# A change to a kernel

A Trainium2 kernel in Tile. Each change is traced through the code before it is run; then its result is given, and at the end why.

## The reference

~~~python
import jax, jax.numpy as jnp
from jax import lax
import numpy as np
D_MODEL = 1024
BATCH = 1
SEQ = 1024
DEPTH = 1
N_META = 16
ATTN_HEADS = 8
HEAD_DIM = D_MODEL // 16
D_ATTN = ATTN_HEADS * HEAD_DIM
CONV_GROUPS = 8
D_CONV = D_MODEL // 2
CONV_WIDTH = 3
D_MIX = D_ATTN + D_CONV
Q_BLOCK = 128
EPS = 1e-6
SPLIT_SIZES = (D_ATTN, D_ATTN, D_ATTN, ATTN_HEADS, D_ATTN, D_CONV, D_CONV, D_CONV, D_CONV)
D_IN = sum(SPLIT_SIZES)
SPLIT_POINTS = tuple(int(s) for s in np.cumsum(SPLIT_SIZES)[:-1])
kernel_name = "hymba_fox_shortconv_hybrid"
def _rmsnorm(x, g):
    xf = x.astype(jnp.float32)
    y = xf * lax.rsqrt(jnp.mean(xf * xf, axis=-1, keepdims=True) + EPS)
    return (y * g.astype(jnp.float32)).astype(x.dtype)
def _group_rmsnorm(y, g, n_groups):
    lead = y.shape[:-1]
    c = y.shape[-1]
    yf = y.astype(jnp.float32).reshape(lead + (n_groups, c // n_groups))
    yf = yf * lax.rsqrt(jnp.mean(yf * yf, axis=-1, keepdims=True) + EPS)
    return (yf.reshape(lead + (c,)) * g.astype(jnp.float32)).astype(y.dtype)
def _fox_attention(q, k, v, cum_logf):
    b, l, h, dh = q.shape
    scale = dh ** -0.5
    key_pos = jnp.arange(l)
    c_keys = jnp.transpose(cum_logf, (0, 2, 1))
    def block(args):
        q_blk, c_blk, t_blk = args
        s = jnp.einsum('bqhd,bkhd->bhqk', q_blk, k,
                       preferred_element_type=jnp.float32) * scale
        s = s + jnp.transpose(c_blk, (0, 2, 1))[..., :, None] - c_keys[:, :, None, :]
        s = jnp.where(key_pos[None, :] <= t_blk[:, None], s, -jnp.inf)
        p = jax.nn.softmax(s, axis=-1)
        return jnp.einsum('bhqk,bkhd->bqhd', p.astype(v.dtype), v)
    out_meta = block((q[:, :N_META], cum_logf[:, :N_META], key_pos[:N_META]))
    n_blk = (l - N_META) // Q_BLOCK
    q_r = jnp.transpose(q[:, N_META:].reshape(b, n_blk, Q_BLOCK, h, dh), (1, 0, 2, 3, 4))
    c_r = jnp.transpose(cum_logf[:, N_META:].reshape(b, n_blk, Q_BLOCK, h), (1, 0, 2, 3))
    t_r = key_pos[N_META:].reshape(n_blk, Q_BLOCK)
    out_r = lax.map(block, (q_r, c_r, t_r))
    out_r = jnp.transpose(out_r, (1, 0, 2, 3, 4)).reshape(b, l - N_META, h, dh)
    return jnp.concatenate([out_meta, out_r], axis=1)
def _causal_depthwise_conv(x, w):
    c = x.shape[-1]
    return lax.conv_general_dilated(
        x, w.reshape(CONV_WIDTH, 1, c).astype(x.dtype),
        window_strides=(1,), padding=[(CONV_WIDTH - 1, 0)],
        dimension_numbers=('NWC', 'WIO', 'NWC'), feature_group_count=c)
def _hybrid_layer(h, norm_g, w_in, b_f, conv_w, attn_norm_g, conv_norm_g, w_out):
    b, l, _ = h.shape
    u = _rmsnorm(h, norm_g)
    proj = jnp.einsum('bld,de->ble', u, w_in)
    q, k, v, f_logit, z_attn, gate_b, gate_c, xc, z_conv = jnp.split(proj, SPLIT_POINTS, axis=-1)
    log_f = jax.nn.log_sigmoid(f_logit.astype(jnp.float32) + b_f.astype(jnp.float32))
    cum_logf = jnp.cumsum(log_f, axis=1)
    shp = (b, l, ATTN_HEADS, HEAD_DIM)
    attn = _fox_attention(q.reshape(shp), k.reshape(shp), v.reshape(shp), cum_logf)
    y_attn = _group_rmsnorm(attn.reshape(b, l, D_ATTN), attn_norm_g, ATTN_HEADS) * jax.nn.silu(z_attn)
    conv = _causal_depthwise_conv(gate_c * xc, conv_w)
    y_conv = _group_rmsnorm(gate_b * conv, conv_norm_g, CONV_GROUPS) * jax.nn.silu(z_conv)
    mix = jnp.concatenate([y_attn, y_conv], axis=-1)
    return h + jnp.einsum('ble,ed->bld', mix, w_out)
def setup_inputs(seed: int = 0) -> dict:
    key = jax.random.key(seed)
    ks = jax.random.split(key, 10)
    f32 = jnp.float32
    x = jax.random.normal(ks[0], (BATCH, SEQ, D_MODEL), f32)
    meta = jax.random.normal(ks[1], (N_META, D_MODEL), f32)
    norm_g = 1.0 + 0.02 * jax.random.normal(ks[2], (DEPTH, D_MODEL), f32)
    w_in = jax.random.normal(ks[3], (DEPTH, D_MODEL, D_IN), f32) * D_MODEL ** -0.5
    b_f = jax.random.uniform(ks[4], (DEPTH, ATTN_HEADS), f32, minval=1.0, maxval=5.0)
    conv_w = jax.random.normal(ks[5], (DEPTH, CONV_WIDTH, D_CONV), f32) * CONV_WIDTH ** -0.5
    attn_norm_g = 1.0 + 0.02 * jax.random.normal(ks[6], (DEPTH, D_ATTN), f32)
    conv_norm_g = 1.0 + 0.02 * jax.random.normal(ks[7], (DEPTH, D_CONV), f32)
    w_out = jax.random.normal(ks[8], (DEPTH, D_MIX, D_MODEL), f32) * D_MIX ** -0.5
    final_norm_g = 1.0 + 0.02 * jax.random.normal(ks[9], (D_MODEL,), f32)
    return {"x": x, "meta": meta, "norm_g": norm_g, "w_in": w_in, "b_f": b_f,
            "conv_w": conv_w, "attn_norm_g": attn_norm_g, "conv_norm_g": conv_norm_g,
            "w_out": w_out, "final_norm_g": final_norm_g}
def reference(x, meta, norm_g, w_in, b_f, conv_w, attn_norm_g, conv_norm_g, w_out, final_norm_g):
    b = x.shape[0]
    meta_b = jnp.broadcast_to(meta.astype(x.dtype)[None], (b, N_META, x.shape[-1]))
    h = jnp.concatenate([meta_b, x], axis=1)
    for layer in range(DEPTH):
        h = _hybrid_layer(h, norm_g[layer], w_in[layer], b_f[layer], conv_w[layer],
                          attn_norm_g[layer], conv_norm_g[layer], w_out[layer])
    return _rmsnorm(h[:, N_META:], final_norm_g)
_drawn_inputs = setup_inputs
def setup_inputs(seed=0):
    import zlib
    import numpy as np
    out = dict(_drawn_inputs(seed))
    spreads = {}
    factors = {'norm_g': 2.755, 'attn_norm_g': 7.539, 'conv_norm_g': 8.0, 'final_norm_g': 2.846}
    for name, (base, spread) in spreads.items():
        noise = np.random.default_rng([zlib.crc32(name.encode()), seed]).standard_normal(out[name].shape)
        drawn = base * np.exp(spread * noise) if base else spread * noise
        out[name] = __import__('jax').numpy.asarray(drawn.astype(out[name].dtype))
    for name, factor in factors.items():
        out[name] = (out[name] * factor).astype(out[name].dtype)
    return out
~~~

## The kernel

This version passes the check below. Parts that the changes do not touch are left out, as marked.

~~~python
from contextlib import ExitStack
import concourse.bass as bass
import concourse.tile as tile
from concourse import mybir
from concourse.masks import make_identity
from concourse._compat import with_exitstack
F32 = mybir.dt.float32
BF16 = mybir.dt.bfloat16
F32R = mybir.dt.float32r
AF = mybir.ActivationFunctionType
ALU = mybir.AluOpType
AX = mybir.AxisListType
PSUM = bass.MemoryType.PSUM
DRAM = bass.MemoryType.DRAM
P = 128
L = 1040
NM = 16
S = 1024
D = 1024
KT = 8
HEADS = 8
DH = 64
EPS = 1e-6
NEG = -1.0e30
KCH = ((0, 348), (348, 346), (694, 346))
CCH = ((14, 342), (356, 342), (698, 342))
QCH = ((NM, 512), (NM + 512, 512))
SCH = tuple(tuple((a, b - a) for a, b in zip(e, e[1:])) for e in (
    (0, 144), (0, 272), (0, 400), (0, 264, 528), (0, 328, 656), (0, 392, 784), (0, 456, 912), (0, 346, 692, 1040)))
@with_exitstack
def hybrid_kernel(ctx, tc, hT, h, w_q, w_vf, w_m, w_o, gn, bf, cw, ga, gc, gf, out):
    nc = tc.nc
    R_SIDE = "right"
    TABLES = "natural_log_exp_and_others"
    def f(ap):
        return ap.bitcast(F32)
    def tables():
        tc.keep_in_program_order(nc.scalar.preload_act_table_set(TABLES))
    const = ctx.enter_context(tc.tile_pool(name="const", bufs=1))
    dram = ctx.enter_context(tc.tile_pool(name="dram", bufs=1, space=DRAM))
    gnt = const.tile([P, KT], F32, name="gnt")
    tc.keep_in_program_order(nc.scalar.dma_start(gnt, gn))
    tables()
    qd = [dram.tile([2, P, S], F32, name=f"qd{i}") for i in range(4)]
    kd = [dram.tile([2, P, L], F32, name=f"kd{i}") for i in range(4)]
    vd = dram.tile([HEADS, P, 9 * P], F32, name="vd")
    cd = dram.tile([2, HEADS, 9 * P], F32, name="cd")
    yd = [dram.tile([P, S], F32, name=f"yd{i}") for i in range(8)]
    ident = const.tile([P, P], F32, name="ident")
    make_identity(nc, ident)
    blk = const.tile([P, P], F32R, name="blk")
    MASKW = 456
    maskn = const.tile([P, MASKW], F32, name="maskn")
    nc.gpsimd.memset(maskn, 0.0)
    nc.gpsimd.affine_select(out=maskn, in_=maskn, pattern=[[-1, MASKW]], compare_op=ALU.is_ge,
                            fill=NEG, base=MASKW - P, channel_multiplier=1)
    epst = const.tile([P, 1], F32, name="epst")
    nc.vector.memset(epst, EPS)
    bft = const.tile([P, HEADS], F32, name="bft")
    cwt = const.tile([P, 4, 3], F32, name="cwt")
    gat = const.tile([P, 4], F32, name="gat")
    gct = const.tile([P, 4], F32, name="gct")
    rtok = const.tile([P, 9], F32, name="rtok")
    rbc = const.tile([P, L], F32, name="rbc")
    r2bc = const.tile([P, L], F32, name="r2bc")
    def rsqrt_small(pool, v, r, tag):
        n = v.shape[-1]
        t = pool.tile([P, n], F32, name=f"{tag}t")
        nc.scalar.activation(t, v, AF.Ln, scale=2.0 ** -40)
        nc.scalar.activation(t, t, AF.Exp, scale=-0.5)
        u = pool.tile([P, n], F32, name=f"{tag}u")
        w = pool.tile([P, n], F32, name=f"{tag}w")
        nc.vector.tensor_scalar_mul(w, v, -0.5 * 2.0 ** -60)
        nc.vector.tensor_mul(u, t, w)
        nc.vector.tensor_mul(u, u, t)
        nc.vector.scalar_tensor_tensor(r, u, 1.5 * 2.0 ** -20, t, ALU.add, ALU.mult)
    def behind(ins):
        tc.keep_in_program_order(ins)
    FIN = (4, 12)
    FIN3 = (8, 1)
    SPLIT_AT = 0
    def after(ins, name):
        tc.add_manual_dep(ins.ins, name, mybir.DependencyInfo(
            mybir.DependencyClass.NoSync, mybir.DependencyReason.SCHED_ONLY), reason="pace")
    out_marks = []
    def pinned(ins):
        tc.keep_in_program_order(ins)
    def hi_pool(hi, src):
        nc.gpsimd.tensor_scalar(hi, src, 1.0, 1.0, ALU.mult, ALU.mult)
    def lo_vec(lo, src, hi):
        nc.vector.tensor_tensor(lo, src, f(hi), ALU.subtract)
    xctx = ExitStack()
    xpool = xctx.enter_context(tc.tile_pool(name="xpool", bufs=1, side=R_SIDE))
    wp = xctx.enter_context(tc.tile_pool(name="wp", bufs=2, side=R_SIDE))
    xhi, xlo = [], []
    for k in range(KT):
        xhi.append(xpool.tile([P, L], F32R, name=f"xhi{k}"))
        xlo.append(xpool.tile([P, L], F32R, name=f"xlo{k}"))
# ... lines 99 to 102 left out
    def load_w(m):
        staged[m] = wp.tile([P, KT, P], F32, name="wm", bufs=1)
        ins = nc.sync.dma_start(staged[m], w_m[m].rearrange("p (k c) -> p k c", k=KT))
        if m < 4:
            behind(ins)
    def split_w(m):
        ws = staged.pop(m)
        whi = wp.tile([P, KT, P], F32R, name="wmhi")
        wlo = wp.tile([P, KT, P], F32R, name="wmlo")
        hi_pool(whi, ws)
        lo_vec(wlo, ws, whi)
        ready[m] = whi, wlo
    def block_steps(m, chunks, psum, done):
        at = order.index(m)
        nxt = order[at + 1] if at + 1 < len(order) else None
        steps = []
# ... lines 119 to 140 left out
        return steps
    def run(steps):
        for _, s in steps:
            s()
    with ExitStack() as ca:
        ps1 = ca.enter_context(tc.tile_pool(name="ps1", bufs=7, space=PSUM))
        psx = ca.enter_context(tc.tile_pool(name="psx", bufs=1, space=PSUM))
        psum1 = lambda: ps1.tile([P, 512], F32, name="ps")
        kp = ca.enter_context(tc.tile_pool(name="kp", bufs=2))
        qk = ca.enter_context(tc.tile_pool(name="qk", bufs=1))
        st = ca.enter_context(tc.tile_pool(name="st", bufs=2))
        sm = ca.enter_context(tc.tile_pool(name="sm", bufs=1))
        ones = sm.tile([P, P], F32, name="ones")
        nc.gpsimd.memset(ones, 1.0)
        tri = sm.tile([P, P], F32, name="tri")
        nc.gpsimd.affine_select(out=tri, in_=ones, pattern=[[1, P]], compare_op=ALU.is_ge,
                                fill=0.0, base=0, channel_multiplier=-1)
        blk32 = sm.tile([P, P], F32, name="blk32")
# ... lines 159 to 162 left out
        zero = sm.tile([P, 512], BF16, name="zero")
        nc.vector.memset(zero, 0.0)
        pw = psx.tile([P, 512], F32, name="px")
        for i in range(8):
            nc.tensor.matmul(pw, zero[:, :P], zero, start=True, stop=True)
        psq = [[(psx if (m, c) == (3, 1) else ps1).tile([P, 512], F32, name="px" if (m, c) == (3, 1) else "ps")
                for c in range(2)] for m in range(4)]
        with ExitStack() as c1:
            wq = c1.enter_context(tc.tile_pool(name="wq", bufs=3))
            for k in range(KT):
                ws = wq.tile([P, 512], F32, name="ws")
                xs = wq.tile([P, L], F32, name="xs")
                whi = wq.tile([P, 512], F32R, name="wqhi")
                wlo = wq.tile([P, 512], F32R, name="wqlo")
# ... lines 177 to 198 left out
            qraw = [[qk.tile([P, 512], F32, name=f"qraw{m}{c}") for c in range(2)] for m in range(4)]
# ... lines 200 to 202 left out
            ss = sm.tile([P, 9], F32, name="ss")
            nc.vector.memset(ss, 1.0)
            for j in range(9):
                n = P if j < 8 else NM
                ht = st.tile([P, D], F32, name="ht")
# ... lines 208 to 211 left out
        for b in range(3):
            pr = psx.tile([P, 512], F32, name="px")
# ... lines 214 to 220 left out
        wv = ca.enter_context(tc.tile_pool(name="wv", bufs=1))
        vhi = [wv.tile([P, 520], F32R, name=f"wvhi{k}") for k in range(KT)]
        vlo = [wv.tile([P, 520], F32R, name=f"wvlo{k}") for k in range(KT)]
        def k_done(m):
            kf = kp.tile([P, L], F32, name="kf")
            kh = kp.tile([P, L], F32R, name="kh")
            kl = kp.tile([P, L], F32R, name="kl")
            def done(c, ps):
                t0, w = KCH[c]
                cs = slice(t0, t0 + w)
                nc.vector.tensor_mul(kf[:, cs], ps[:, :w], rbc[:, cs])
                nc.scalar.copy(kh[:, cs], kf[:, cs])
                lo_vec(kl[:, cs], kf[:, cs], kh[:, cs])
                if c == 2:
                    nc.sync.dma_start(kd[m][0], f(kh))
                    nc.sync.dma_start(kd[m][1], f(kl))
            return done
        k0 = block_steps(0, KCH, psum1, k_done(0))
        run(k0[:1])
        for k in range(KT):
            ws = st.tile([P, 520], F32, name="wvs")
# ... lines 242 to 246 left out
        for m in range(4):
            for c in range(2):
# ... lines 249 to 251 left out
                qh = st.tile([P, 512], F32R, name="qh")
                ql = st.tile([P, 512], F32R, name="ql")
# ... lines 254 to 257 left out
        fl = wv.tile([P, 9, HEADS], F32, name="fl")
        nc.gpsimd.memset(fl, 0.0)
        xend = st.tile([P, D], F32R, name="ht")[:, 0:KT * 48].rearrange("p (k c) -> p k c", k=KT)
# ... lines 261 to 265 left out
        for j in (0, 1, 2, 3, 5, 6, 7, 4, 8):
# ... lines 267 to 276 left out
            if n < P:
                both = st.tile([P, D], F32, name="ht")
# ... lines 279 to 284 left out
            vt = vts[j] = st.tile([P, HEADS, DH], F32, name="vt")
# ... lines 286 to 294 left out
            vv = st.tile([P, HEADS, 2, DH], F32R, name="vv")
# ... lines 296 to 299 left out
        lf = wv.tile([P, 9, HEADS], F32, name="lf")
        ab = wv.tile([P, 9, HEADS], F32, name="ab")
        acc = wv.tile([P, 9, HEADS], F32, name="acc")
        nc.scalar.activation(ab, fl, AF.Abs)
        nc.scalar.activation(ab, ab, AF.Exp, scale=-1.0)
        nc.scalar.activation(ab, ab, AF.Ln, bias=1.0)
        nc.vector.scalar_tensor_tensor(lf, fl, 0.0, ab, ALU.min, ALU.subtract)
        nc.vector.memset(acc[:, 0, :], 0.0)
        for j in range(1, 9):
            nc.vector.tensor_add(acc[:, j, :], acc[:, j - 1, :], lf[:, j - 1, :])
        run(block_steps(2, KCH, psum1, k_done(2)))
        pc = psx.tile([P, 512], F32, name="px")
        pcv = pc[:, :72].rearrange("p (h j) -> p h j", h=HEADS)
        nc.tensor.matmul(pcv, tri, lf.rearrange("p j h -> p h j"), start=True, stop=False)
        nc.tensor.matmul(pcv, ones, acc.rearrange("p j h -> p h j"), start=False, stop=True)
        cn = wv.tile([P, 72], F32, name="cn")
        nc.vector.tensor_scalar_mul(cn, pc[:, :72], -1.0)
        half = block_steps(3, KCH, psum1, k_done(3))
        run(half[:8])
        pt = psx.tile([P, 512], F32, name="px")
        nc.tensor.transpose(pt[:72, :P], cn, ident)
        ct = wv.tile([72, P], F32, name="ct")
        nc.vector.tensor_copy(ct, pt[:72, :P])
        ch = wv.tile([72, P], F32R, name="ch")
        cl = wv.tile([72, P], F32R, name="cl")
        nc.scalar.copy(ch, ct)
        lo_vec(cl, ct, ch)
        nc.sync.dma_start(cd[0].rearrange("h (j p) -> (h j) p", p=P), f(ch))
        nc.sync.dma_start(cd[1].rearrange("h (j p) -> (h j) p", p=P), f(cl))
        run(half[8:])
    own = ctx.enter_context(tc.tile_pool(name="own", bufs=1, reuse_waits="tile"))
    cp = ExitStack()
    pj = ctx.enter_context(tc.tile_pool(name="pj", bufs=2, space=PSUM, reuse_waits="tile"))
    psn = cp.enter_context(tc.tile_pool(name="psn", bufs=3, space=PSUM, reuse_waits="tile"))
    pst = cp.enter_context(tc.tile_pool(name="pst", bufs=2, space=PSUM, reuse_waits="tile"))
    pso = cp.enter_context(tc.tile_pool(name="pso", bufs=1, space=PSUM, reuse_waits="tile"))
    stk = ctx.enter_context(tc.tile_pool(name="stk", bufs=2, reuse_waits="tile"))
    pnp = cp.enter_context(tc.tile_pool(name="pnp", bufs=1, reuse_waits="tile"))
    pp = cp.enter_context(tc.tile_pool(name="pp", bufs=3, reuse_waits="tile"))
    cv_ = xctx.enter_context(tc.tile_pool(name="cv", bufs=1, side=R_SIDE, reuse_waits="tile"))
    psumj = lambda: pj.tile([P, 512], F32, name="pj")
    NORM_LAG = 6.1
    norms, open_norm, written = [], [], []
    def norm(y, g, z, res):
        nc.scalar.activation(res, y, AF.Square)
        sh = own.tile([P, 512], F32R, name="gsh")
        sl = own.tile([P, 512], F32R, name="gsl")
        nc.scalar.copy(sh, res)
        lo_vec(sl, res, sh)
        def rest():
            pm = (outs["psm"].tile([P, 512], F32, name="pm") if "psm" in outs else psumj())
            pinned(nc.tensor.matmul(pm, blk, sh, start=True, stop=False))
            pinned(nc.tensor.matmul(pm, blk, sl, start=False, stop=True))
            nc.scalar.activation(res, pm, AF.Ln, bias=epst[:, 0:1])
            nc.scalar.activation(res, res, AF.Exp, scale=-0.5)
            nc.vector.tensor_mul(res, res, y)
            nc.vector.scalar_tensor_tensor(res, res, g, z, ALU.mult, ALU.mult)
        return rest
    def tick(x):
        if open_norm:
            open_norm[1] -= x
            if open_norm[1] <= 0.0:
                open_norm[0]()
                open_norm.clear()
        elif norms:
            open_norm.extend((norms.pop(0)(), NORM_LAG))
    def silu(z):
        a = own.tile([P, 512], F32, name="otmp")
        nc.scalar.activation(a, z, AF.Abs)
        nc.scalar.activation(a, a, AF.Exp, scale=-1.0)
        nc.scalar.activation(a, a, AF.Ln, bias=1.0)
        nc.vector.scalar_tensor_tensor(a, z, 0.0, a, ALU.min, ALU.subtract)
        nc.scalar.activation(a, a, AF.Exp)
        nc.vector.tensor_mul(z, z, a)
    zsil, heads, outs, gated, soon = {}, {}, {}, set(), []
    filler = []
    late = []
    for i in range(4):
        box = {}
        def c_done(c, ps, box=box):
            if c == 0:
                box["cx"] = cv_.tile([P, 1026], F32, name="cx")
            t0, w = CCH[c]
            nc.vector.tensor_mul(box["cx"][:, t0 - 14:t0 - 14 + w], ps[:, :w], r2bc[:, t0:t0 + w])
        def x_done(c, ps, box=box, i=i):
            cx = box["cx"]
            t0, w = CCH[c]
            sl = slice(t0 - 14, t0 - 14 + w)
            nc.vector.tensor_mul(cx[:, sl], ps[:, :w], cx[:, sl])
            if c == 2:
                cv = box["cv"] = cv_.tile([P, S], F32, name="cv")
                nc.gpsimd.tensor_scalar(cv, cx[:, 2:1026], cwt[:, i, 2:3], 1.0, ALU.mult, ALU.mult)
                nc.vector.scalar_tensor_tensor(cv, cx[:, 1:1025], cwt[:, i, 1:2], cv, ALU.mult, ALU.add)
                nc.vector.scalar_tensor_tensor(cv, cx[:, 0:1024], cwt[:, i, 0:1], cv, ALU.mult, ALU.add)
                nc.vector.tensor_mul(cv, cv, rbc[:, NM:L])
        def b_done(c, ps, box=box):
            cs = slice(512 * c, 512 * c + 512)
            nc.vector.tensor_mul(box["cv"][:, cs], ps, box["cv"][:, cs])
        def zc_done(c, ps, box=box):
            if c == 0:
                box["zc"] = cv_.tile([P, S], F32, name="zc")
            nc.vector.tensor_mul(box["zc"][:, 512 * c:512 * c + 512], ps, rbc[:, NM + 512 * c:NM + 512 * c + 512])
            silu(box["zc"][:, 512 * c:512 * c + 512])
        def z_done(c, ps, box=box, i=i):
            if c == 0:
                zsil[i] = own.tile([P, S], F32, name="zs", bufs=2)
            nc.vector.tensor_mul(zsil[i][:, 512 * c:512 * c + 512], ps, rbc[:, NM + 512 * c:NM + 512 * c + 512])
            silu(zsil[i][:, 512 * c:512 * c + 512])
            if c == 1:
                gated.add(len(gated))
                finish_soon()
        def fin(c, box=box, i=i):
            cs = slice(512 * c, 512 * c + 512)
            def go():
                y = own.tile([P, 512], F32, name="gy", bufs=2)
                rest = norm(box["cv"][:, cs], gct[:, i:i + 1], box["zc"][:, cs], y)
                def end():
                    rest()
                    nc.sync.dma_start(yd[4 + i][:, cs], y)
                    written.append(4 + i)
                return end
            norms.insert(0, go)
        mine = block_steps(4 + 4 * i, CCH, psumj, c_done)
        for at, s in late:
            mine[at:at] = [(0.0, s)]
        gate = block_steps(20 + i, QCH, psumj, z_done)
        last = block_steps(6 + 4 * i, QCH, psumj, b_done)
# ... lines 427 to 435 left out
    ORDER = (4, 5, 6, 0, 1, 2, 7, 3)
    whi, wlo, mhi, mlo = {}, {}, {}, {}
    wanted, rooms, done = [], [], []
    def room(what):
        name = ("q1", "k1", "q2", "k2")[len(rooms) % 4]
        rooms.append(what)
        return f(stk.tile([P, S if name[0] == "q" else L], F32R, name=name)[:, 0:S])
    def room_v():
        return stk.tile([P, 9, P], F32R, name="v2")[:, 0:8, :].rearrange("p j x -> p (j x)")
    def fetch():
        for what in list(wanted):
            if len(rooms) >= 8 and rooms[-8] not in done:
                return
            kind, i = what
            if kind == "y" and written.count(i) < 2:
                continue
            wanted.remove(what)
            loaded[what] = room(what)
            nc.sync.dma_start(loaded[what], w_o[i * P:(i + 1) * P, :] if kind == "w" else
                              yd[i] if kind == "y" else h[NM + i * P:NM + (i + 1) * P, :])
    loaded = {}
    def out_tiles(pool, e, *parts):
        for d, name in parts:
            d[e] = pool.tile([P, D], F32R, name=f"{name}{e}")
    def load_out(e):
        w, y = loaded["w", e], loaded["y", e]
        for ins in (nc.scalar.copy(whi[e], w), nc.scalar.copy(mhi[e], y)):
            if out_marks:
                after(ins, out_marks[-1])
        nc.gpsimd.tensor_tensor(wlo[e], w, f(whi[e]), ALU.subtract)
        lo_vec(mlo[e], y, mhi[e])
        done.extend((("w", e), ("y", e)))
        fetch()
    S_AT = ((0.0, 0.5), (0.0, 0.425), (0.0, 0.37))
    T_AT = (0.065, 0.08)
    V_END = 0.975
    V_LAG = 3
    WAIT = (0, 0.375, 3.3)
    SOON = 0.2
    HEAD = 15.75
    LEFT = 2.75
    FAST = 0.5
    pn = [pnp.tile([P, (j + 1) * P + 32], F32, name=f"pn{j}") for j in range(8)]
    nmx, smx = [], []
    for c in range(2):
        nmx.append(pnp.tile([P, 4, 3], F32, name=f"nmx{c}"))
        smx.append(pnp.tile([P, 4, 3], F32, name=f"smx{c}"))
        nc.gpsimd.memset(nmx[c], -NEG)
        nc.gpsimd.memset(smx[c], 0.0)
    def load_head(hd):
        m, e = divmod(hd, 2)
        es = slice(DH * e, DH * e + DH)
        q1 = stk.tile([P, S], F32R, name="q1")
        q2 = stk.tile([P, S], F32R, name="q2")
        k1 = stk.tile([P, L], F32R, name="k1")
        k2 = stk.tile([P, L], F32R, name="k2")
        v2 = stk.tile([P, 9, P], F32R, name="v2")
        nc.gpsimd.memset(f(q2[DH:DH + 2, :]), 1.0)
        nc.sync.dma_start(f(q1[0:DH]), qd[m][0, es, :])
        nc.sync.dma_start(f(k1[0:DH]), kd[m][0, es, :])
        nc.sync.dma_start(f(q1[DH:P]), qd[m][1, es, :])
        nc.sync.dma_start(f(k1[DH:P]), kd[m][0, es, :])
        nc.sync.dma_start(f(q2[0:DH]), qd[m][0, es, :])
        nc.sync.dma_start(f(k2[0:DH]), kd[m][1, es, :])
        nc.sync.dma_start(f(k2[DH:DH + 2, :]), cd[:, hd, 0:L])
        nc.sync.dma_start(f(v2).rearrange("p j x -> p (j x)"), vd[hd])
        heads[hd] = q1, q2, k1, k2, v2
    load_head(0)
    def s_step(hd, j, i):
        q1, q2, k1, k2, _ = heads[hd]
        c = j // 4
        k0, w = SCH[j][i]
        last = i == len(SCH[j]) - 1
        qs, ks = slice(j * P, j * P + P), slice(k0, k0 + w)
        ps = psn.tile([P, 512], F32, name="pn")
        pinned(nc.tensor.matmul(ps[:, :w], q1[:, qs], k1[:, ks], start=True, stop=False))
        pinned(nc.tensor.matmul(ps[:, :w], q2[:DH + 2, qs], k2[:DH + 2, ks], start=False, stop=True))
        at = (slice(None), j % 4, slice(i, i + 1))
        if last:
            nc.vector.tensor_tensor_reduce(ps[:, :w], ps[:, :w], maskn[:, MASKW - w:], op0=ALU.add, op1=ALU.min,
                                           scale=-1.0, scalar=-NEG, accum_out=nmx[c][at])
        else:
            nc.vector.tensor_reduce(nmx[c][at], ps[:, :w], AX.X, ALU.max, negate=True)
        nc.scalar.activation(pn[j][:, ks], ps[:, :w], AF.Exp, bias=nmx[c][at], scale=-1.0 if last else 1.0,
                             accum_out=smx[c][at])
    def s_end(c):
        mx = pnp.tile([P, 4], F32, name="mx")
        nc.vector.tensor_reduce(mx, nmx[c], AX.X, ALU.min)
        e = pnp.tile([P, 4, 3], F32, name="e")
        nc.gpsimd.tensor_tensor(e, mx.unsqueeze(2).broadcast_to([P, 4, 3]), nmx[c], ALU.subtract)
        nc.scalar.activation(e, e, AF.Exp)
        t = pnp.tile([P, 4, 3], F32, name="t")
        nc.gpsimd.tensor_mul(t, e, smx[c])
        s = pnp.tile([P, 4], F32, name="s")
        nc.gpsimd.tensor_add(s, t[:, :, 0], t[:, :, 1])
        nc.gpsimd.tensor_add(s, s, t[:, :, 2])
        nc.vector.reciprocal(s, s)
        fc = pnp.tile([P, 4, 3], F32, name="fc", bufs=2)
        nc.gpsimd.tensor_mul(fc, e, s.unsqueeze(2).broadcast_to([P, 4, 3]))
        for i in range(3):
            for j in range(4 * c, 4 * c + 4):
                if i < len(SCH[j]):
                    k0, w = SCH[j][i]
                    nc.gpsimd.tensor_scalar(pn[j][:, k0:k0 + w], pn[j][:, k0:k0 + w], fc[:, j % 4, i:i + 1], 1.0,
                                            ALU.mult, ALU.mult)
    def t_step(c, kt, box):
        ks = slice(kt * P, kt * P + P)
        at = max(0, kt - 4 * c) * P
        pt = pst.tile([P, 512], F32, name="pt")
        for j in range(4 * c + 3, max(4 * c, kt) - 1, -1):
            q0 = (j - 4 * c) * P
            pinned(nc.tensor.transpose(pt[:, q0:q0 + P], pn[j][:, ks], ident))
        if kt > 4 * c:
            at -= 32
            corner = slice(at, at + 32)
            nc.vector.memset(pt[:, corner], 0.0)
            at0 = 64 if kt == 4 and c == 0 else 0
            nc.vector.transpose(pt[at0:at0 + 32, corner], pn[kt - 1][96:P, kt * P:kt * P + 32])
        ph = pp.tile([P, 512], F32R, name="ph")
        pl = pp.tile([P, 512], F32R, name="pl")
        nc.scalar.copy(ph[:, at:], pt[:, at:])
        if kt < 4 * c + 4:
            lo_vec(pl[:, at:], pt[:, at:], ph[:, at:])
            box[kt] = at, kt, (ph, pl)
        else:
            lo_vec(ph[at0 + 32:at0 + 64, at:], pt[at0:at0 + 32, at:], ph[at0:at0 + 32, at:])
            box[kt] = at, 8, (ph,)
    def v_step(hd, c, kt, box):
        at, vk, parts = box.pop(kt)
        v2 = heads[hd][4]
        if kt == 0:
            box["po"] = pso.tile([P, 512], F32, name="po")
        po = box["po"]
        for i, t in enumerate(parts):
            pinned(nc.tensor.matmul(po[:, at:], v2[:, vk, :], t[:, at:], start=(kt == 0 and i == 0),
                                    stop=(kt == 4 * c + 4 and i == len(parts) - 1)))
    def fold(hd, c, box):
        m, e = divmod(hd, 2)
        if (m, "o") not in outs:
            outs[m, "o"] = own.tile([P, S], F32, name="o", bufs=2)
        o = outs[m, "o"]
        po = box["po"]
        a, b = (slice(0, DH), slice(DH, P)) if e == 0 else (slice(DH, P), slice(0, DH))
        tmp = own.tile([P, 512], F32, name="otmp")
        nc.scalar.copy(tmp[a], po[b])
        nc.vector.tensor_tensor(o[a, 512 * c:512 * c + 512], po[a], tmp[a], ALU.add)
    def attn_finish(m, c):
        cs = slice(512 * c, 512 * c + 512)
        def go():
            y = own.tile([P, 512], F32, name="gy", bufs=2)
            rest = norm(outs[m, "o"][:, cs], gat[:, m:m + 1], zsil[m][:, cs], y)
            def end():
                rest()
                nc.sync.dma_start(yd[m][:, cs], y)
                written.append(m)
            return end
        norms.append(go)
    def finish_soon(m=None, c=None):
        if m is not None:
            soon.append((m, c))
        while soon and soon[0][0] in gated:
            attn_finish(*soon.pop(0))
    for j in range(8):
        nc.gpsimd.memset(pn[j][:, (j + 1) * P + NM:], 0.0)
    def spread(steps, todo, lo, hi):
        whole = sum(x for x, _ in todo) or 1.0
        at = 0.0
        for x, s in todo:
            steps.append((lo + (hi - lo) * (at + x / 2) / whole, x, s))
            at += x
    stages = []
    for g in range(-1, 2 * HEADS):
        steps = []
        if g >= 0 and g % 2 == 0 and g // 2 + 1 < HEADS:
            steps.append((0.0, 0.0, lambda hd=g // 2 + 1: load_head(hd)))
        if g + 1 < 2 * HEADS:
            hd, c = (g + 1) // 2, g % 2
            todo = [(2 * SCH[j][i][1] / 2400.0, lambda hd=hd, j=j, i=i: s_step(hd, j, i))
                    for j in range(4 * c, 4 * c + 4) for i in range(len(SCH[j]))]
            lo, hi = S_AT[g % 2 if g >= 0 else 2]
            spread(steps, todo, lo, hi)
            steps.append((hi, WAIT[g % 2 if g >= 0 else 2], lambda c=c: s_end(c)))
        if g >= 0:
            hd, c = g // 2, 1 - g % 2
            box = {}
            tv = []
            nk = 4 * c + 5
            for kt in range(nk + V_LAG):
                if kt < nk:
                    w = 512 - max(0, (kt - 4 * c) * P - 32)
                    tv.append((w / 1200.0, lambda c=c, kt=kt, box=box: t_step(c, kt, box)))
                if kt >= V_LAG:
                    w = 512 - max(0, (kt - V_LAG - 4 * c) * P - 32)
                    tv.append((w / 1200.0, lambda hd=hd, c=c, kt=kt - V_LAG, box=box: v_step(hd, c, kt, box)))
            spread(steps, tv, T_AT[c], V_END)
            steps.append((0.99, 0.0, lambda hd=hd, c=c, box=box: fold(hd, c, box)))
            if g > 0 and (g - 1) % 4 >= 2:
                steps.append((0.05, SOON, lambda m=(g - 1) // 4, c=g % 2: finish_soon(m, c)))
        stages.append([(x, s) for _, x, s in sorted(steps, key=lambda t: t[0])])
    def weave(main, units, head, left):
        rest = sum(x for x, _ in main)
        more = sum(x for x, _ in units) - left
        owed = head
        for x, s in [(0.0, lambda: None)] + main:
            owed += x * more / max(rest, 0.1)
            rest -= x
            s()
            tick(x)
            while units and owed > 0.0:
                y, u = units.pop(0)
                u()
                tick(y)
# ... lines 648 to 652 left out
    finish_soon(3, 0)
    cp.close()
    mixa = ctx.enter_context(tc.tile_pool(name="mixa", bufs=1, reuse_waits="tile"))
    st = ctx.enter_context(tc.tile_pool(name="st6", bufs=3, reuse_waits="tile"))
    ps6 = ctx.enter_context(tc.tile_pool(name="ps6", bufs=5, space=PSUM, reuse_waits="tile"))
    outs["psm"] = ctx.enter_context(tc.tile_pool(name="psm", bufs=1, space=PSUM, reuse_waits="tile"))
    cells = [(t, c, 512) for t in range(7) for c in (0, 512)] + [(7, 0, 512), (7, 512, 256), (7, 768, 256)]
    AHEAD = 7
    s2s, held = {}, {}
    def open_cell(n):
        if n % 7 < 2:
            held[n] = psumj()
        else:
            held[n] = ps6.tile([P, 512], F32, name="p6")
    def out_mm(n, es):
        t, c0, w = cells[n]
        tt, cs = slice(t * P, t * P + P), slice(c0, c0 + w)
        for e in es:
            for i, (a, b) in enumerate(((mhi[e], whi[e]), (mhi[e], wlo[e]), (mlo[e], whi[e]))):
                ins = nc.tensor.matmul(held[n][:, :w], a[:, tt], b[:, cs], start=(e == ORDER[0] and i == 0),
                                       stop=(e == ORDER[-1] and i == 2))
                if n < AHEAD:
                    pinned(ins)
        return ins.ins.name
    def finish(n):
        t, c0, w = cells[n]
        ps, hh = held.pop(n), loaded["h", t]
        at, of = (c0 > 0) + (c0 > 512), 2 if t < 7 else 3
        if at == 0:
            s2s[t] = epst
        cs = slice(c0, c0 + w)
        nc.vector.tensor_add(hh[:, cs], ps[:, :w], hh[:, cs])
        sq = own.tile([P, 512], F32, name="gy", bufs=2)
        s2 = st.tile([P, 1], F32, name="s2")
        nc.scalar.activation(sq[:, :w], hh[:, cs], AF.Square, accum_out=s2)
        s1 = st.tile([P, 1], F32, name="s1", bufs=6)
# ... lines 689 to 693 left out
        r1 = st.tile([P, 1], F32, name="r1")
# ... lines 695 to 716 left out
    for i, e in enumerate(ORDER):
        if i == 2:
            xctx.close()
            wo = ctx.enter_context(tc.tile_pool(name="wo", bufs=1, side=R_SIDE, reuse_waits="tile"))
# ... lines 721 to 724 left out
        for k, n in enumerate(ring):
# ... lines 726 to 728 left out
            if k == 0:
                out_marks.append(name)
                if 2 <= i < 7:
                    if ORDER[i + 1] == 2:
                        mhi[2] = own.tile([P, S], F32, name="zs", bufs=2).bitcast(F32R)
                        mlo[2] = own.tile([P, S], F32, name="o", bufs=2).bitcast(F32R)
# ... lines 735 to 743 left out
_COLS = {"q": 0, "k": 512, "v": 1024, "f": 1536, "z": 1544, "b": 2056, "c": 2568, "x": 3080, "zc": 3592}
def kernel(x, meta, norm_g, w_in, b_f, conv_w, attn_norm_g, conv_norm_g, w_out, final_norm_g):
    import numpy as np
    import concourse.bacc as bacc
    from concourse.bass_utils import run_bass_kernel_spmd
    def a(v):
        return np.asarray(v)
# ... lines 751 to 756 left out
    w_m = np.stack([w[:, c:c + P].reshape(KT, P, P).transpose(1, 0, 2).reshape(P, KT * P) for c in blocks])
    cols = lambda v: np.ascontiguousarray(v.reshape(-1, P).T)
    arrays = {
        "hT": h.T.reshape(KT, P, L).transpose(1, 0, 2),
# ... lines 761 to 769 left out
        "gc": cols(a(conv_norm_g)[0]),
        "gf": a(final_norm_g)[None, :],
    }
    nc = bacc.Bacc("TRN2", target_bir_lowering=False, num_devices=1)
    feed, args = {}, []
    for name, v in arrays.items():
        v = np.ascontiguousarray(v)
        feed[f"in_{name}"] = v
        args.append(nc.dram_tensor(f"in_{name}", v.shape, mybir.dt.from_np(v.dtype), kind="ExternalInput").ap())
    args.append(nc.dram_tensor("out_0", (S, D), F32, kind="ExternalOutput").ap())
    with tile.TileContext(nc, schedule_with_timeline_sim=True) as tc:
        hybrid_kernel(tc, *args)
    r = run_bass_kernel_spmd(nc, [feed], core_ids=[0])
    return r.results[0]["out_0"].reshape(1, S, D)
~~~

## The check

Each version is built for the chip and then run in the instruction-level simulator with its race detector on. The run must end, and the outputs must be finite and agree with the reference within bounds. A version can fail by a data race, a semaphore race, a deadlock, NaN or inf, wrong values, a read of memory that it has not written, or a refusal by the build. The simulator fills memory that was never written with NaN and refuses most reads of bytes that still belong to an earlier tile. Tile gives a tile its slot at its first write; tiles of one tag take their slots in the order in which the code first writes them, while other ready work may be reordered; a deadlock over slots is found when the kernel is built.

## Change 1, to the kernel above

~~~diff
--- before.py
+++ after.py
@@ -45,6 +45,7 @@
     kd = [dram.tile([2, P, L], F32, name=f"kd{i}") for i in range(4)]
     vd = dram.tile([HEADS, P, 9 * P], F32, name="vd")
     cd = dram.tile([2, HEADS, 9 * P], F32, name="cd")
+    md = [dram.tile([8, P], F32, name=f"md{i}") for i in range(2 * HEADS)]
     yd = [dram.tile([P, S], F32, name=f"yd{i}") for i in range(8)]
     ident = const.tile([P, P], F32, name="ident")
     make_identity(nc, ident)
@@ -330,27 +331,42 @@
     own = ctx.enter_context(tc.tile_pool(name="own", bufs=1, reuse_waits="tile"))
     cp = ExitStack()
     pj = ctx.enter_context(tc.tile_pool(name="pj", bufs=2, space=PSUM, reuse_waits="tile"))
-    psn = cp.enter_context(tc.tile_pool(name="psn", bufs=3, space=PSUM, reuse_waits="tile"))
-    pst = cp.enter_context(tc.tile_pool(name="pst", bufs=2, space=PSUM, reuse_waits="tile"))
+    psn = cp.enter_context(tc.tile_pool(name="psn", bufs=2, space=PSUM, reuse_waits="tile"))
+    pst = cp.enter_context(tc.tile_pool(name="pst", bufs=3, space=PSUM, reuse_waits="tile"))
     pso = cp.enter_context(tc.tile_pool(name="pso", bufs=1, space=PSUM, reuse_waits="tile"))
     stk = ctx.enter_context(tc.tile_pool(name="stk", bufs=2, reuse_waits="tile"))
     pnp = cp.enter_context(tc.tile_pool(name="pnp", bufs=1, reuse_waits="tile"))
-    pp = cp.enter_context(tc.tile_pool(name="pp", bufs=3, reuse_waits="tile"))
+    pp = cp.enter_context(tc.tile_pool(name="pp", bufs=4, reuse_waits="tile"))
     cv_ = xctx.enter_context(tc.tile_pool(name="cv", bufs=1, side=R_SIDE, reuse_waits="tile"))
     psumj = lambda: pj.tile([P, 512], F32, name="pj")
     NORM_LAG = 6.1
     norms, open_norm, written = [], [], []
-    def norm(y, g, z, res):
+    def norm(y, g, z, res, s=None):
         nc.scalar.activation(res, y, AF.Square)
         sh = own.tile([P, 512], F32R, name="gsh")
         sl = own.tile([P, 512], F32R, name="gsl")
         nc.scalar.copy(sh, res)
         lo_vec(sl, res, sh)
+        if s is not None:
+            th = own.tile([P, 512], F32R, name="gth")
+            tl = own.tile([P, 512], F32R, name="gtl")
+            nc.scalar.copy(th, s)
+            lo_vec(tl, s, th)
         def rest():
+            if s is not None:
+                pd = (outs["psm"].tile([P, 512], F32, name="pm") if "psm" in outs else psumj())
+                pinned(nc.tensor.matmul(pd, blk, th, start=True, stop=False))
+                pinned(nc.tensor.matmul(pd, blk, tl, start=False, stop=True))
+                d2 = own.tile([P, 512], F32, name="gd2")
+                nc.scalar.activation(d2, pd, AF.Square, scale=DH * EPS ** 0.5)
             pm = (outs["psm"].tile([P, 512], F32, name="pm") if "psm" in outs else psumj())
             pinned(nc.tensor.matmul(pm, blk, sh, start=True, stop=False))
             pinned(nc.tensor.matmul(pm, blk, sl, start=False, stop=True))
-            nc.scalar.activation(res, pm, AF.Ln, bias=epst[:, 0:1])
+            if s is None:
+                nc.scalar.activation(res, pm, AF.Ln, bias=epst[:, 0:1])
+            else:
+                nc.vector.tensor_add(res, pm, d2)
+                nc.scalar.activation(res, res, AF.Ln)
             nc.scalar.activation(res, res, AF.Exp, scale=-0.5)
             nc.vector.tensor_mul(res, res, y)
             nc.vector.scalar_tensor_tensor(res, res, g, z, ALU.mult, ALU.mult)
@@ -471,17 +487,15 @@
     V_END = 0.975
     V_LAG = 3
     WAIT = (0, 0.375, 3.3)
+    ROW = 0.12
     SOON = 0.2
     HEAD = 15.75
     LEFT = 2.75
     FAST = 0.5
-    pn = [pnp.tile([P, (j + 1) * P + 32], F32, name=f"pn{j}") for j in range(8)]
-    nmx, smx = [], []
+    nmx = []
     for c in range(2):
         nmx.append(pnp.tile([P, 4, 3], F32, name=f"nmx{c}"))
-        smx.append(pnp.tile([P, 4, 3], F32, name=f"smx{c}"))
         nc.gpsimd.memset(nmx[c], -NEG)
-        nc.gpsimd.memset(smx[c], 0.0)
     def load_head(hd):
         m, e = divmod(hd, 2)
         es = slice(DH * e, DH * e + DH)
@@ -490,76 +504,80 @@
         k1 = stk.tile([P, L], F32R, name="k1")
         k2 = stk.tile([P, L], F32R, name="k2")
         v2 = stk.tile([P, 9, P], F32R, name="v2")
-        nc.gpsimd.memset(f(q2[DH:DH + 2, :]), 1.0)
+        nc.gpsimd.memset(f(q1[DH:DH + 4, :]), 1.0)
+        nc.gpsimd.memset(f(k1[DH:DH + 4, :]), 1.0)
         nc.sync.dma_start(f(q1[0:DH]), qd[m][0, es, :])
         nc.sync.dma_start(f(k1[0:DH]), kd[m][0, es, :])
-        nc.sync.dma_start(f(q1[DH:P]), qd[m][1, es, :])
-        nc.sync.dma_start(f(k1[DH:P]), kd[m][0, es, :])
-        nc.sync.dma_start(f(q2[0:DH]), qd[m][0, es, :])
-        nc.sync.dma_start(f(k2[0:DH]), kd[m][1, es, :])
-        nc.sync.dma_start(f(k2[DH:DH + 2, :]), cd[:, hd, 0:L])
+        nc.sync.dma_start(f(k1[DH:DH + 2, :]), cd[:, hd, 0:L])
+        nc.sync.dma_start(f(q2[0:DH]), qd[m][1, es, :])
+        nc.sync.dma_start(f(k2[0:DH]), kd[m][0, es, :])
+        nc.sync.dma_start(f(q2[DH:P]), qd[m][0, es, :])
+        nc.sync.dma_start(f(k2[DH:P]), kd[m][1, es, :])
         nc.sync.dma_start(f(v2).rearrange("p j x -> p (j x)"), vd[hd])
         heads[hd] = q1, q2, k1, k2, v2
     load_head(0)
     def s_step(hd, j, i):
-        q1, q2, k1, k2, _ = heads[hd]
+        q1, _, k1, _, _ = heads[hd]
         c = j // 4
         k0, w = SCH[j][i]
         last = i == len(SCH[j]) - 1
-        qs, ks = slice(j * P, j * P + P), slice(k0, k0 + w)
         ps = psn.tile([P, 512], F32, name="pn")
-        pinned(nc.tensor.matmul(ps[:, :w], q1[:, qs], k1[:, ks], start=True, stop=False))
-        pinned(nc.tensor.matmul(ps[:, :w], q2[:DH + 2, qs], k2[:DH + 2, ks], start=False, stop=True))
+        pinned(nc.tensor.matmul(ps[:, :w], q1[:DH + 2, j * P:j * P + P], k1[:DH + 2, k0:k0 + w],
+                                start=True, stop=True))
         at = (slice(None), j % 4, slice(i, i + 1))
         if last:
             nc.vector.tensor_tensor_reduce(ps[:, :w], ps[:, :w], maskn[:, MASKW - w:], op0=ALU.add, op1=ALU.min,
                                            scale=-1.0, scalar=-NEG, accum_out=nmx[c][at])
         else:
             nc.vector.tensor_reduce(nmx[c][at], ps[:, :w], AX.X, ALU.max, negate=True)
-        nc.scalar.activation(pn[j][:, ks], ps[:, :w], AF.Exp, bias=nmx[c][at], scale=-1.0 if last else 1.0,
-                             accum_out=smx[c][at])
-    def s_end(c):
+    def s_end(c, box):
         mx = pnp.tile([P, 4], F32, name="mx")
         nc.vector.tensor_reduce(mx, nmx[c], AX.X, ALU.min)
-        e = pnp.tile([P, 4, 3], F32, name="e")
-        nc.gpsimd.tensor_tensor(e, mx.unsqueeze(2).broadcast_to([P, 4, 3]), nmx[c], ALU.subtract)
-        nc.scalar.activation(e, e, AF.Exp)
-        t = pnp.tile([P, 4, 3], F32, name="t")
-        nc.gpsimd.tensor_mul(t, e, smx[c])
-        s = pnp.tile([P, 4], F32, name="s")
-        nc.gpsimd.tensor_add(s, t[:, :, 0], t[:, :, 1])
-        nc.gpsimd.tensor_add(s, s, t[:, :, 2])
-        nc.vector.reciprocal(s, s)
-        fc = pnp.tile([P, 4, 3], F32, name="fc", bufs=2)
-        nc.gpsimd.tensor_mul(fc, e, s.unsqueeze(2).broadcast_to([P, 4, 3]))
-        for i in range(3):
-            for j in range(4 * c, 4 * c + 4):
-                if i < len(SCH[j]):
-                    k0, w = SCH[j][i]
-                    nc.gpsimd.tensor_scalar(pn[j][:, k0:k0 + w], pn[j][:, k0:k0 + w], fc[:, j % 4, i:i + 1], 1.0,
-                                            ALU.mult, ALU.mult)
-    def t_step(c, kt, box):
-        ks = slice(kt * P, kt * P + P)
-        at = max(0, kt - 4 * c) * P
+        box["mx"] = pnp.tile([P, 8], F32R, name="mx2")
+        nc.vector.tensor_copy(box["mx"][:, 0:4], mx)
+        lo_vec(box["mx"][:, 4:8], mx, box["mx"][:, 0:4])
+    def s_row(hd, c, box):
+        ps = psn.tile([P, 512], F32, name="pn")
+        pinned(nc.tensor.transpose(ps[:8, :P], f(box["mx"]), ident))
+        mr = pnp.tile([8, P], F32, name="mr")
+        nc.scalar.copy(mr, ps[:8, :P])
+        nc.sync.dma_start(md[2 * hd + c], mr)
+        q1 = heads[hd][0]
+        nc.sync.dma_start(f(q1[DH + 2:DH + 4, 512 * c:512 * c + 512]),
+                          md[2 * hd + c].rearrange("(r j) p -> r (j p)", r=2))
+    def t_step(hd, c, kt, box):
+        q1, q2, k1, k2, _ = heads[hd]
+        end = kt == 4 * c + 4
+        at = kt * P - NM - 512 * c
+        a0 = max(at, 0)
+        qs = slice(512 * c + a0, 512 * c + 512)
+        r0 = DH if end and c == 0 else 0
+        rs = slice(r0, r0 + NM) if end else slice(0, P)
+        ks = slice(kt * P - r0, kt * P + (NM if end else P))
         pt = pst.tile([P, 512], F32, name="pt")
-        for j in range(4 * c + 3, max(4 * c, kt) - 1, -1):
-            q0 = (j - 4 * c) * P
-            pinned(nc.tensor.transpose(pt[:, q0:q0 + P], pn[j][:, ks], ident))
-        if kt > 4 * c:
-            at -= 32
-            corner = slice(at, at + 32)
-            nc.vector.memset(pt[:, corner], 0.0)
-            at0 = 64 if kt == 4 and c == 0 else 0
-            nc.vector.transpose(pt[at0:at0 + 32, corner], pn[kt - 1][96:P, kt * P:kt * P + 32])
+        pinned(nc.tensor.matmul(pt[:rs.stop, a0:], k2[:, ks], q2[:, qs], start=True, stop=False))
+        pinned(nc.tensor.matmul(pt[:rs.stop, a0:], k1[:DH + 4, ks], q1[:DH + 4, qs], start=False, stop=True))
+        pf = pp.tile([P, 512], F32, name="pf" if kt else "ps", bufs=3 if kt else 2)
+        nc.scalar.activation(pf[rs, a0:], pt[rs, a0:], AF.Exp)
+        if kt >= 4 * c:
+            tri_ = pf[rs, a0:min(at + P, 512)]
+            nc.gpsimd.affine_select(out=tri_, in_=tri_, pattern=[[1, tri_.shape[-1]]], compare_op=ALU.is_ge,
+                                    fill=0.0, base=a0 - at, channel_multiplier=-1)
         ph = pp.tile([P, 512], F32R, name="ph")
-        pl = pp.tile([P, 512], F32R, name="pl")
-        nc.scalar.copy(ph[:, at:], pt[:, at:])
-        if kt < 4 * c + 4:
-            lo_vec(pl[:, at:], pt[:, at:], ph[:, at:])
-            box[kt] = at, kt, (ph, pl)
+        if end:
+            nc.gpsimd.memset(f(ph[:, a0:]), 0.0)
+            nc.scalar.copy(ph[rs, a0:], pf[rs, a0:])
+            lo_vec(ph[r0 + 32:r0 + 32 + NM, a0:], pf[rs, a0:], ph[rs, a0:])
+            box[kt] = a0, 8, (ph,)
         else:
-            lo_vec(ph[at0 + 32:at0 + 64, at:], pt[at0:at0 + 32, at:], ph[at0:at0 + 32, at:])
-            box[kt] = at, 8, (ph,)
+            pl = pp.tile([P, 512], F32R, name="pl")
+            nc.scalar.copy(ph[:, a0:], pf[:, a0:])
+            lo_vec(pl[:, a0:], pf[:, a0:], ph[:, a0:])
+            box[kt] = a0, kt, (ph, pl)
+        if kt == 0:
+            box["sum"] = pf
+        else:
+            nc.gpsimd.tensor_tensor(box["sum"][rs, a0:], box["sum"][rs, a0:], pf[rs, a0:], ALU.add)
     def v_step(hd, c, kt, box):
         at, vk, parts = box.pop(kt)
         v2 = heads[hd][4]
@@ -569,6 +587,7 @@
         for i, t in enumerate(parts):
             pinned(nc.tensor.matmul(po[:, at:], v2[:, vk, :], t[:, at:], start=(kt == 0 and i == 0),
                                     stop=(kt == 4 * c + 4 and i == len(parts) - 1)))
+    sums = {}
     def fold(hd, c, box):
         m, e = divmod(hd, 2)
         if (m, "o") not in outs:
@@ -579,11 +598,16 @@
         tmp = own.tile([P, 512], F32, name="otmp")
         nc.scalar.copy(tmp[a], po[b])
         nc.vector.tensor_tensor(o[a, 512 * c:512 * c + 512], po[a], tmp[a], ALU.add)
+        if (m, c) not in sums:
+            sums[m, c] = own.tile([P, 512], F32, name="osum", bufs=3)
+        tmp = own.tile([P, 512], F32, name="stmp")
+        nc.scalar.copy(tmp[a], box["sum"][b])
+        nc.gpsimd.tensor_tensor(sums[m, c][a], box["sum"][a], tmp[a], ALU.add)
     def attn_finish(m, c):
         cs = slice(512 * c, 512 * c + 512)
         def go():
             y = own.tile([P, 512], F32, name="gy", bufs=2)
-            rest = norm(outs[m, "o"][:, cs], gat[:, m:m + 1], zsil[m][:, cs], y)
+            rest = norm(outs[m, "o"][:, cs], gat[:, m:m + 1], zsil[m][:, cs], y, sums.pop((m, c)))
             def end():
                 rest()
                 nc.sync.dma_start(yd[m][:, cs], y)
@@ -595,8 +619,6 @@
             soon.append((m, c))
         while soon and soon[0][0] in gated:
             attn_finish(*soon.pop(0))
-    for j in range(8):
-        nc.gpsimd.memset(pn[j][:, (j + 1) * P + NM:], 0.0)
     def spread(steps, todo, lo, hi):
         whole = sum(x for x, _ in todo) or 1.0
         at = 0.0
@@ -614,7 +636,9 @@
                     for j in range(4 * c, 4 * c + 4) for i in range(len(SCH[j]))]
             lo, hi = S_AT[g % 2 if g >= 0 else 2]
             spread(steps, todo, lo, hi)
-            steps.append((hi, WAIT[g % 2 if g >= 0 else 2], lambda c=c: s_end(c)))
+            mbox = {}
+            steps.append((hi, WAIT[g % 2 if g >= 0 else 2], lambda c=c, mbox=mbox: s_end(c, mbox)))
+            steps.append((hi + ROW, 0.0, lambda hd=hd, c=c, mbox=mbox: s_row(hd, c, mbox)))
         if g >= 0:
             hd, c = g // 2, 1 - g % 2
             box = {}
@@ -622,10 +646,10 @@
             nk = 4 * c + 5
             for kt in range(nk + V_LAG):
                 if kt < nk:
-                    w = 512 - max(0, (kt - 4 * c) * P - 32)
-                    tv.append((w / 1200.0, lambda c=c, kt=kt, box=box: t_step(c, kt, box)))
+                    w = 512 - max(0, (kt - 4 * c) * P - NM)
+                    tv.append((w / 1200.0, lambda hd=hd, c=c, kt=kt, box=box: t_step(hd, c, kt, box)))
                 if kt >= V_LAG:
-                    w = 512 - max(0, (kt - V_LAG - 4 * c) * P - 32)
+                    w = 512 - max(0, (kt - V_LAG - 4 * c) * P - NM)
                     tv.append((w / 1200.0, lambda hd=hd, c=c, kt=kt - V_LAG, box=box: v_step(hd, c, kt, box)))
             spread(steps, tv, T_AT[c], V_END)
             steps.append((0.99, 0.0, lambda hd=hd, c=c, box=box: fold(hd, c, box)))
@@ -770,7 +794,8 @@
         "gc": cols(a(conv_norm_g)[0]),
         "gf": a(final_norm_g)[None, :],
     }
-    nc = bacc.Bacc("TRN2", target_bir_lowering=False, num_devices=1)
+    nc = bacc.Bacc("TRN2", target_bir_lowering=False, num_devices=1,
+                   dynamic_dma_scratch_size=2048)
     feed, args = {}, []
     for name, v in arrays.items():
         v = np.ascontiguousarray(v)
~~~

### Trace

1. The hunks in order:
- `md`: 16 DRAM tiles [8,128].
- PSUM: `psn` 3 to 2, `pst` 2 to 3. `pp` goes to 4 buffers.
- `norm`: optional `s`, new tags `gth`, `gtl`, `gd2`, and a second PSUM tile `pd`.
- `ROW`; `pn` and `smx` dropped.
- `load_head`: rows of q1, k1, q2, k2 rearranged.
- `s_step`: one matmul, maximum only. `s_end` makes `mx2`; `s_row` sends it through `md` into q1 rows 66:68.
- `t_step`: computes transposed scores, exponent, causal select, hi/lo parts and running sum.
- `fold`: `osum` (3 buffers) and `stmp`. `attn_finish` passes the sum.
- `pn` memsets dropped; stage lists gain `s_row` and new widths.
- `dynamic_dma_scratch_size=2048`.

2. PSUM: `pj` 2 + `psn` 2 + `pst` 3 + `pso` 1 = 8 banks, the number on the chip. Each [P,512] F32 tile is 2 KiB, one bank.

3. SBUF in the attention phase. `pp` was 6 x 2048 = 12288 bytes; it is now 4 `ph` + 4 `pl` + 3 `pf` + 2 `ps` = 13 x 2048 = 26624. `own` gains `gth`, `gtl`, `gd2`, three `osum` and `stmp`: 7 x 2048 = 14336. `pn` drops 36 x 128 + 8 x 32 = 4864 floats = 19456 bytes, and `mr` costs 512. Net growth is about 9.7 KB. In the last phase only the 14336 of `own` remains. The Trainium skill's SBUF page puts the descriptor scratch at 16 KiB, so lowering it to 2048 frees 14336. Both growths are covered if the builder reserves that amount.

4. Score operands. Rows 64:68 of q1 and k1 are set to 1.0, then k1 64:66 receives `cd`. `s_step` contracts 66 rows: hi*hi plus 1 * (-cum). `t_step` adds k2/q2, which is hi*lo in rows 0:64 and lo*hi in rows 64:128. It contracts 68 rows of q1/k1, where k1 66:68 = 1 and q1 66:68 = `mx` hi/lo. All 128 rows of q2 and k2 are written by DMA. No row is unwritten, and the compute operands start at 0 or 64.

5. Does the maximum row arrive in the right columns? `mx2` column r*4+j becomes row r*4+j after transpose, and `"(r j) p -> r (j p)"` puts it at column j*128+p of row r. The destination is columns 512c to 512c+511. `mx` is the negative maximum, so the sum is s minus max. At g=-1 s runs for (0,c=1), and g=0 runs t for (0,1) while s runs for (0,0). Each `s_row` is emitted one stage before its consumer. Tile tracks the DMA through DRAM and the q1 write. It closes.

6. Trips of `t_step` for c=0. kt=0: `at`=-16, a0=0, full width, so `box["sum"]` is written in all columns. kt=1: at=112, columns 112:512. kt=3: at=368, columns 368:512. kt=4: at=496, r0=64, ks=448:528, so 80 output rows and rows 64:80 hold keys 512:528. For c=1, kt=8: at=496, ks=1024:1040, rows 0:16. kt=2 with c=1 has at=-272, a0=0 and no select.

7. Mask formula: a0-at+i-p equals query position 16+512c+a0+i minus key 128kt+p. At c=0, kt=1 it is i-p over 128 columns; columns after 240 are all allowed. For the end tile p must count from the slice's start at row 64; the Trainium skill does not say, so this stays a small risk.

8. End parts: `ph[:, a0:]` is zeroed, hi goes to r0:r0+16 and lo to r0+32:r0+48. Those offsets match the old 64/96 and 0/32 placement of tile 8 in `v2`. The `lo_vec` inputs share a start quadrant. GpSimd touches only SBUF: `pf`, `ph`, sums. It closes.

9. Normalisation algebra: y=o/s gives o/sqrt(mean o^2 + EPS s^2). `fold` joins the two 64-row halves of key sums. If `blk` averages over 64 rows, as its use for the group mean requires, pd = s/64, and scale DH*sqrt(EPS) squared restores EPS*s^2. Both heads of m fill `osum` before its use. The values agree, and Ln sees a positive number.

10. Slots. `ph`/`pl` live for kt-3 to kt, four tiles, matching 4 buffers. In `rest`, `pd` is read by Square before `pm` needs its bank, with one `psm` in the last phase; the Square waits on nothing later. `osum` is written first at the ends of g=0, 1, 4, 5. The fourth needs (0,1) released; its `finish_soon` is issued at g=3, subject to `gated` and the conv norms put in front. The unit order is left out, so a deadlock is possible but not shown.

11. What values pass through the exponent? Formerly `maskn` added NEG before Exp. Now `nc.scalar.activation(pf[rs, a0:], pt[rs, a0:], AF.Exp)` runs on unmasked scores, and the select comes after. The subtracted maximum covers allowed keys only. At kt=1, query column 112 (position 128) also meets key 255, 127 positions in its future.

12. Size of that argument: -cum rises with key position. The RMS-normed input carries `norm_g` near 2.755, so the forget logit has standard deviation about 2.755 around b_f, drawn from 1 to 5. For a head with b_f near 1.4, the mean of -log_sigmoid is about 0.75, so 127 positions give about 95, with a spread of about 13 between blocks. q·k/8 has standard deviation about 7.6; masked keys near the corner can add 15 to 20, and the row's own maximum takes off about 10. The largest argument is around 100 to 120.

13. F32 exp overflows above about 88.7. Among eight heads one with b_f below about 2.3 is very likely, so `pf` would hold +inf in the masked corner. Does it reach the result? `affine_select` fills 0.0 by selection rather than by a product, and `ph`, `pl` and the sum read after it. The output would be finite if selection is clean. The inf in `pf`, however, is an intermediate, and the check also names NaN or inf.

14. Correction to step 13's certainty: b_f is drawn and the figures are estimates. The old kernel never had this exposure, because the arguments of its score Exp were at most about zero.

15. Weighing: the layout, maximum routing, mask and sums close. The main open risks are the `osum` slots, the space total and the overflow before the select. The overflow is met in the first diagonal tiles, is data-driven and independent of schedule, and is likely for the drawn gates. The forecast is an inf on the way, with a pass if only the finite output is judged.

Verdict before the run: it produces NaN or inf (chance of passing: 42 in 100).

### Result

The version produced NaN or inf.

~~~text
NonfiniteError: dt.float32@pt_2085_set+240:[[512, 128], [1, 272]]_acted has 1 nonfinite elements, 0.0028722426470588233%
~~~

## Trying a fix

Steps 11 to 13 found this fault. Start 240 is `a0` for `kt=2, c=0` or `kt=6, c=1`, both diagonal; 128 x 272 is the `Exp` extent, and one element of 34816 is the printed percentage. The masked scores need a ceiling before `Exp`.

~~~diff
--- before.py
+++ after.py
@@ -559,4 +559,7 @@
         pinned(nc.tensor.matmul(pt[:rs.stop, a0:], k1[:DH + 4, ks], q1[:DH + 4, qs], start=False, stop=True))
         pf = pp.tile([P, 512], F32, name="pf" if kt else "ps", bufs=3 if kt else 2)
+        if kt >= 4 * c:
+            corner = pt[rs, a0:min(at + P, 512)]
+            nc.vector.tensor_scalar(corner, corner, 30.0, 1.0, ALU.min, ALU.mult)
         nc.scalar.activation(pf[rs, a0:], pt[rs, a0:], AF.Exp)
         if kt >= 4 * c:
~~~

The ceiling of 30 covers every column with a masked key, so `Exp` stays finite there and the select still writes 0.0. Allowed scores lie near or below zero and pass unchanged. No tile is added. The end tile's select at partition 64 and its `GpSimd` add to the running sum could still fail; those hidden faults are the main risk. Chance of passing: 72 in 100.

The patched version passed the check.

The pass confirms the overflow and that no second fault hid behind it in the simulator; the patched version was not run on a chip. The ceiling cures the fault: no argument above 30 reaches `Exp` in the columns that the select covers, and allowed scores are left as they were. It gives up a direct step from matmul to `Exp` in each diagonal tile, where VectorE must first pass over `corner`.

## Why change 1 failed

The deciding rule comes from the message: an inf in the result of an activation, here `Exp`, fails the check, even where a later select is to write 0.0. The order comes from the code. Before the change `tensor_tensor_reduce` added `maskn` in place, and `Exp` read the result, so no score of a forbidden key reached it without the mask. Which head it was is not printed, nor which element of the tile.

On a chip (not run) the inf would sit only where the select writes 0.0, so harm is unclear.

The trace in hindsight. Step 11 decided it, with steps 12 and 13 sizing the exponent. Step 15 says the overflow is "met in the first diagonal tiles". The reported tile is the third diagonal tile of its stage in either case, with two diagonal tiles (`kt` = 0 and 1, or 4 and 5) emitted ahead of it. Step 12's sizes were estimates on random draws.

The result settles that inf on the way is judged and that these inputs reach it. The patched version keeps the select that step 7 doubted at start 64, and its values agreed, which supports a partition count from the slice's start. The slot doubt of step 10 rested on the left-out unit order, and the space doubt of step 3 on the builder's reservation; the patched version keeps both arrangements and was accepted.

To carry over. When a causal mask moves from before an exponent to after it, bound the argument at the masked positions too: a maximum taken over allowed keys does not cover them, and a growing bias such as a negated cumulative log gate can overflow there.
